# A change to a kernel

A Trainium2 kernel in raw Bass. Each change is traced through the code before it is run; then its result is given, and at the end why.

## The inputs

From the reference program:

~~~python
D_MODEL = 1024
BATCH = 1
SEQ = 256
DEPTH = 2
CHUNK = 64
N_MIXERS = 2
RMS_EPS = 1e-6
SWA_WINDOW = 128
SWA_CHUNKS = SWA_WINDOW // CHUNK
A_HEADS = 16
A_KV_HEADS = 4
A_GROUP = A_HEADS // A_KV_HEADS
A_HEAD_DIM = 64
A_Q_DIM = A_HEADS * A_HEAD_DIM
A_KV_DIM = A_KV_HEADS * A_HEAD_DIM
A_QKV_DIM = A_Q_DIM + 2 * A_KV_DIM
B_QK_HEADS = 8
B_V_HEADS = 16
B_HEAD_DIM = 128
B_QK_DIM = B_QK_HEADS * B_HEAD_DIM
B_V_DIM = B_V_HEADS * B_HEAD_DIM
B_CONV_DIM = 2 * B_QK_DIM + B_V_DIM
B_IN_DIM = B_CONV_DIM + B_V_DIM + 2 * B_V_HEADS
CONV_WIDTH = 4
D_FF_DENSE = 2816
N_EXPERTS = 8
TOP_K = 2
D_FF_EXPERT = 3584
kernel_name = 'hybrid_swa_sink_gdn_moe_trunk'
_drawn_inputs = setup_inputs
def setup_inputs(seed: int = 0) -> dict:
    key = jax.random.key(seed)
    ks = jax.random.split(key, 24)
    n_a = (DEPTH + 1) // 2
    n_b = DEPTH // 2
    f32 = jnp.float32
    def w(k, shape, fan_in):
        return jax.random.normal(k, shape, f32) * (fan_in ** -0.5)
    dt = jnp.exp(jax.random.uniform(ks[9], (n_b, B_V_HEADS), f32, np.log(1e-3), np.log(1e-1)))
    return {
        'x': jax.random.normal(ks[0], (BATCH, SEQ, D_MODEL), f32),
        'norm_g': 1.0 + 0.02 * jax.random.normal(ks[1], (DEPTH, 2, D_MODEL), f32),
        'final_norm_g': 1.0 + 0.02 * jax.random.normal(ks[2], (D_MODEL,), f32),
        'attn_w_qkv': w(ks[3], (n_a, D_MODEL, A_QKV_DIM), D_MODEL),
        'attn_b_qkv': 0.02 * jax.random.normal(ks[4], (n_a, A_QKV_DIM), f32),
        'attn_sinks': 0.5 * jax.random.normal(ks[5], (n_a, A_HEADS), f32),
        'attn_w_o': w(ks[6], (n_a, A_Q_DIM, D_MODEL), A_Q_DIM),
        'dn_w_in': w(ks[7], (n_b, D_MODEL, B_IN_DIM), D_MODEL),
        'dn_conv_w': w(ks[8], (n_b, CONV_WIDTH, B_CONV_DIM), CONV_WIDTH),
        'dn_a_log': jnp.log(jax.random.uniform(ks[10], (n_b, B_V_HEADS), f32, 1.0, 16.0)),
        'dn_dt_bias': dt + jnp.log(-jnp.expm1(-dt)),
        'dn_norm_g': 1.0 + 0.02 * jax.random.normal(ks[11], (n_b, B_HEAD_DIM), f32),
        'dn_w_o': w(ks[12], (n_b, B_V_DIM, D_MODEL), B_V_DIM),
        'ffn_w_gate': w(ks[13], (n_a, D_MODEL, D_FF_DENSE), D_MODEL),
        'ffn_w_up': w(ks[14], (n_a, D_MODEL, D_FF_DENSE), D_MODEL),
        'ffn_w_down': w(ks[15], (n_a, D_FF_DENSE, D_MODEL), D_FF_DENSE),
        'moe_w_router': w(ks[16], (n_b, D_MODEL, N_EXPERTS), D_MODEL),
        'moe_w_gate': w(ks[17], (n_b, N_EXPERTS, D_MODEL, D_FF_EXPERT), D_MODEL),
        'moe_w_up': w(ks[18], (n_b, N_EXPERTS, D_MODEL, D_FF_EXPERT), D_MODEL),
        'moe_w_down': w(ks[19], (n_b, N_EXPERTS, D_FF_EXPERT, D_MODEL), D_FF_EXPERT),
    }
def setup_inputs(seed=0):
    import zlib
    import numpy as np
    out = dict(_drawn_inputs(seed))
    spreads = {}
    factors = {}
    for name, (base, spread) in spreads.items():
        noise = np.random.default_rng([zlib.crc32(name.encode()), seed]).standard_normal(out[name].shape)
        drawn = base * np.exp(spread * noise) if base else spread * noise
        out[name] = jnp.asarray(drawn.astype(out[name].dtype))
    for name, factor in factors.items():
        out[name] = (out[name] * factor).astype(out[name].dtype)
    return out
~~~

## The kernel

This version passes the check below. Parts that the changes do not touch are left out, as marked.

~~~python
from contextlib import ExitStack
import numpy as np
import concourse.bass as bass
from concourse import mybir
ALU = mybir.AluOpType
ACT = mybir.ActivationFunctionType
F32 = mybir.dt.float32
F32R = mybir.dt.float32r
I32 = mybir.dt.int32
U32 = mybir.dt.uint32
AX_X = mybir.AxisListType.X
P = 128
SEQ = 256
TB = SEQ // P
D = 1024
KT = D // P
EPS = 1e-6
CHUNK = 64
NCH = SEQ // CHUNK
HEADS, KV_HEADS, HD = 16, 4, 64
QKV = (HEADS + 2 * KV_HEADS) * HD
# ... lines 22 to 27 stand in the diff
IN_DIM = 2 * QK_DIM + 2 * V_DIM + 2 * VH
NE = 8
FFE = 3584
ECH = FFE // 512
BIG = 1e30
PANEL = 2048
RAW, SPLIT = 6, 3
# ... lines 35 to 54 stand in the diff
    for name, a in parts.items():
        TABLE[name] = at
        at += P
        out.append(a.astype(np.float32))
    return np.ascontiguousarray(np.concatenate(out, axis=1))
def alibi():
    slope = np.exp2(-8.0 * np.arange(1, HEADS + 1, dtype=np.float32) / HEADS)
    dist = np.abs(np.arange(CHUNK)[:, None] + CHUNK - np.arange(2 * CHUNK)[None, :]).astype(np.float32)
    a = -(slope.reshape(PAIRS, 2, 1, 1) * dist).transpose(1, 2, 0, 3).reshape(P, PAIRS, 2 * CHUNK)
    first = a.copy()
    first[:, :, :CHUNK] = -BIG
    return np.ascontiguousarray(np.stack([first, a]).astype(np.float32).reshape(2, P, PAIRS * P))
def trunk(nc, x, norm_g, final_norm_g, w_qkv, b_qkv, sinks, w_o, w_in, conv_w, a_log, dt_bias, dn_norm_g,
# ... lines 68 to 70 left out
    bank = [b[:, :] for b in psum]
    base = (nc.sbuf_base + 63) // 64 * 64
    KB = 1024
    def at(name, n, kb, dt=F32, parts=P):
        return nc.alloc_sbuf_tensor_at(name, [parts, n], dt, offset=base + int(kb * KB))
    raw = at("raw", RAW * PANEL, 0)
    whi = at("whi", SPLIT * PANEL, 48, F32R)
    wlo = at("wlo", SPLIT * PANEL, 72, F32R)
# ... lines 79 to 85 stand in the diff
    squares = at("squares", TB * D, W0 + 4)[:, :].rearrange("p (b d) -> p b d", b=TB)
    qkv = at("qkv", TB * QKV, W0 + 12)[:, :].rearrange("p (b d) -> p b d", b=TB)
    qT = at("qT", HEADS * SEQ, W0 + 24)[0:HD, :].rearrange("p (n h q) -> p n h q", n=NCH, h=HEADS)
    kT = at("kT", KV_HEADS * (CHUNK + SEQ), W0 + 40)[0:HD, :].rearrange("p (h t) -> p h t", h=KV_HEADS)
    abias = at("abias", 2 * PAIRS * P, W0 + 45)[:, :].rearrange("p (n f) -> p n f", n=2)
    bqkv = at("bqkv", QKV, W0 + 53)
    sc = at("sc", 2 * PAIRS * P, W0 + 59)[:, :].rearrange("p (n f) -> p n f", n=2)
    pT = at("pT", PAIRS * P, W0 + 67)[:, :].rearrange("p (j c) -> p j c", j=PAIRS)
    vsh = at("vsh", 2 * 256, W0 + 71)[:, :].rearrange("p (n f) -> p n f", n=2)
    hhi = at("hhi", 512, W0 + 16, F32R)
    hlo = at("hlo", 512, W0 + 18, F32R)
    sil = at("sil", 512, W0 + 30)
    hid = at("hid", 512, W0 + 32)
    def eight(name, kb):
        return at(name, 8 * P, W0 + kb)[:, :].rearrange("p (n f) -> p n f", n=8)
    kbe, qdec, off0 = eight("kbe", 0), eight("qdec", 4), eight("off0", 8)
    oall = at("oall", TB * V_DIM, W0 + 12)[:, :].rearrange("p (b d) -> p b d", b=TB)
    prj_v = at("prj_v", TB * 512, W0 + 4)[:, :].rearrange("p (b d) -> p b d", b=TB)
    attnT, wT = eight("attnT", 28), eight("wT", 32)
    cvall = at("cvall", 8 * SEQ, W0 + 36)[:, :].rearrange("p (n f) -> p n f", n=8)
    qdecT, ktail = eight("qdecT", 36), eight("ktail", 40)
    qk = eight("qk", 44)
    vb = eight("vb", 48)
    qkT, off1 = eight("qkT", 52), eight("off1", 52)
    A = eight("A", 56)
    dT, T = eight("dT", 60), eight("T", 60)
    dA, TT = eight("dA", 64), eight("TT", 64)
    gm, Pm = eight("gm", 68), eight("Pm", 68)
    vnew = at("vnew", GH * BH, W0 + 0)[:, :].rearrange("p (h d) -> p h d", h=GH)
    osq = at("osq", 512, W0 + 8)
    otmp = at("otmp", 512, W0 + 10)
    h2hi = at("h2hi", TB * D, W0 + 0, F32R)[:, :].rearrange("p (b d) -> p b d", b=TB)
    h2lo = at("h2lo", TB * D, W0 + 8, F32R)[:, :].rearrange("p (b d) -> p b d", b=TB)
    sel = at("sel", TB * P, W0 + 20, F32R)[:, :].rearrange("p (b s) -> p b s", b=TB)
    selT = at("selT", TB * P, W0 + 21, F32R)
    yhi = at("yhi", D, W0 + 22, F32R)
    ylo = at("ylo", D, W0 + 26, F32R)
    hTf = at("hTf", KT * SEQ, W0 + 34)[:, :].rearrange("p (k t) -> p k t", k=KT)
    gain3 = at("gain3", D, W0 + 42)
    H3 = at("H3", TB * D, W0 + 46)[:, :].rearrange("p (b d) -> p b d", b=TB)
    small_at = [0]
    def small(n):
        a = par[:, small_at[0]:small_at[0] + n]
        small_at[0] += n
        return a
    ms, rs = small(2), small(2)
    halfneg = small(8)
    sink8 = small(8)
    mx, nm, es, ssum, rsum = ([small(8), small(8)] for _ in range(5))
    gcol = small(4 * KT)
    ba = small(TB * 2 * VH)
    sink16 = small(HEADS)
    convw = small(P)
    convw_v = convw.rearrange("p (w t) -> p w t", w=4)
# ... lines 140 to 146 stand in the diff
    topi = small(TB * NE)
    gt, e2, cnt = small(4), small(4), small(1)
    assert small_at[0] <= 964
    wba = at("wba", KT * 2 * VH, W0 + 72.0 - 1)
    npass = at("npass", 1, 131.8125, I32)
    ngain = at("ngain", BH, W0 + 72)
    cwrow = at("cwrow", P, 131.875)
    grow = at("grow", P, 132.875, parts=4 * KT)
    def tb_(name):
        return tabs[:, TABLE[name]:TABLE[name] + P]
    ident = tb_("ident")
    with ExitStack() as ctx:
        def sem(name):
            if name not in sems:
                sems[name] = ctx.enter_context(nc.semaphore(name))
            return sems[name]
# ... lines 163 to 188 left out
        P_IN = len(panels)
# ... lines 190 to 202 left out
        class Split:
            def __init__(self, one):
                self.one, self.n = one, 0
            def upto(self, n):
                while self.n <= min(n, P_MOE - 1):
                    self.one(self.n, self.n)
                    self.n += 1
        def chunk_panel(sp, it, c, i, src):
            sp.wait_ge(lo_ready, it * EP + c * 6 + (P_MOE + 10 - 12 + i - RAW + 1))
# ... lines 212 to 218 stand in the diff
            tile = (2 * g + t) if t < 2 else (8 + 2 * g + t - 2) if t < 4 else (16 + 4 * g + t - 4)
            return convw_v[:, w, tile:tile + 1]
        def group_part(g):
            return oall[:, :, g * 512:(g + 1) * 512]
        block = ctx.enter_context(nc.Block())
        @block.sync
        def _(sp):
            sp.dma_start(X, x[0].rearrange("(b p) d -> p b d", p=P)).then_inc(x_loaded, 16)
            sp.dma_start(tabs[:, :], tab).then_inc(tab_loaded, 16)
# ... lines 228 to 234 left out
            def upto(n0, n1):
                for n in range(n0, n1):
                    panel(n, panels[n][0], n - RAW + 1 if n >= RAW else None)
            upto(0, 2)
# ... lines 239 to 244 left out
            upto(2, P_WO)
            upto(P_WO, P_FFN + 3)
            sp.wait_ge(sem("x_ready"), 2)
            sp.dma_start(wba[:, :].rearrange("p (k n) -> p k n", k=KT),
                         w_in[:, IN_DIM - 2 * VH:].rearrange("(k p) n -> p k n", p=P)).then_inc(phase_b_params, 16)
            sp.dma_start(ngain[:, :], dn_norm_g.partition_broadcast(P)[:, 0]).then_inc(phase_b_params, 16)
            upto(P_FFN + 3, P_DNO)
            upto(P_DNO, P_DNO + 3)
            sp.wait_ge(sem("o_done"), TB * GROUPS)
            sp.dma_start(gain3[:, :], norm_g[1, 1:2, :].partition_broadcast(P)[:, 0]).then_inc(gain_loaded, 16)
            upto(P_DNO + 3, P_MOE)
# ... lines 256 to 276 left out
            def body(e, it):
# ... lines 278 to 281 left out
                with sp.Fori(2, ECH) as c:
                    for i, w in enumerate((e_gate, e_gate, e_up, e_up)):
# ... lines 284 to 302 left out
        def _(pool):
            pool.memset(halfneg, -0.5).then_inc(sem("pool_const"), 1)
            pool.wait_ge(sem("pool_const"), 1)
            def rsqrt(dst, src, n, asked, count, scale):
                pool.wait_ge(sem(asked), count)
                pool.tensor_scalar(src, src, scale, EPS, ALU.mult, ALU.add).then_inc(sem("mean_ready"), 1)
                powers[0] += 1
                pool.wait_ge(sem("mean_ready"), powers[0])
                pool.tensor_tensor(dst, src, halfneg[:, 0:n], ALU.pow).then_inc(sem("rs_ready"), 1)
            powers = [0]
# ... lines 313 to 319 stand in the diff
                rsqrt(rs, ms, 2, "ms_ready", m + 1, 1.0 / D)
            pool.wait_ge(sem("gate_dve"), 2)
            spread_g(0)
            for g in range(GROUPS):
                rsqrt(r8, ss8, 8, "sq_ready", 3 * g + 1, 1.0)
                pool.wait_ge(sem("qkn_ready"), g + 1)
                for src0, dst, fac in ((0, qdec, egc), (2, kbe, ebeta), (2, ktail, etail)):
                    for b in range(TB):
                        s_ = qk[:, 4 * b + src0:4 * b + src0 + 2, :].unsqueeze(2).broadcast_to([P, 2, 2, P])
                        f_ = fac[:, b * VH + g * GH:b * VH + g * GH + GH].rearrange("p (k r) -> p k r", r=2)
                        f_ = f_.unsqueeze(3).broadcast_to([P, 2, 2, P])
                        d_ = dst[:, 4 * b:4 * b + 4, :].rearrange("p (k r) f -> p k r f", r=2)
# ... lines 332 to 341 stand in the diff
                for b in range(TB):
                    z_ = oall[:, b, g * 512:(g + 1) * 512].rearrange("p (h d) -> p h d", h=GH)
# ... lines 344 to 350 stand in the diff
            for m in range(2):
                rsqrt(rs, ms, 2, "ms_ready", 4 + m, 1.0 / D)
        @block.scalar
        def _(act):
            chain = [0]
            def link(i):
                chain[0] += 1
                i.then_inc(sem("act_chain"), 1)
                act.wait_ge(sem("act_chain"), chain[0])
            def hi(n, v):
# ... lines 361 to 363 left out
                act.copy(slot(whi, n, SPLIT), slot(raw, n, RAW)).then_inc(hi_ready, 1)
            hi_panels = Split(hi)
            def split_hi(norm):
# ... lines 367 to 372 left out
                for b in range(TB):
                    i = act.activation(squares[:, b, :], X[:, b, :], ACT.Square, accum_out=ms[:, b:b + 1])
# ... lines 375 to 378 left out
            hi_panels.upto(P_WO - 1)
            act.wait_ge(sem("qkv_ready"), 3)
            act.copy(vsh[HD:P, 0, :], qkv[0:HD, 0, QKV - 256:])
            act.copy(vsh[0:HD, 1, :], qkv[HD:P, 0, QKV - 256:])
            act.copy(vsh[HD:P, 1, :], qkv[0:HD, 1, QKV - 256:]).then_inc(sem("vsh_ready"), 1)
            for f in range(10):
                act.wait_ge(sem("head_psum"), f + 1)
                if f < 2:
                    src = bank[f % 4][0:HD, :].rearrange("p (h t) -> p h t", h=2)
                    dst = kT[:, 2 * f:2 * f + 2, CHUNK:]
                else:
                    src = bank[f % 4][0:HD, :].rearrange("p (h n q) -> p h n q", h=2, n=NCH)
                    dst = qT[:, :, 2 * f - 4:2 * f - 2, :].rearrange("p n h q -> p h n q")
                act.copy(dst, src).then_inc(sem("head_sb"), 1)
            hi_panels.upto(P_WO + 2)
# ... lines 394 to 400 left out
            def probs_T(n):
# ... lines 402 to 404 left out
                for h in range(2):
                    i = act.copy(pT[:, 4 * h:4 * h + 4, :], bank[h].rearrange("p (j c) -> p j c", j=4))
                i.then_inc(sem("pT_ready"), 1)
            def attended_hi(n):
                act.wait_ge(sem("oT_psum"), n + 1)
                o_ = bank[2 + n % 2].rearrange("p (j t) -> p j t", j=PAIRS)
                act.copy(xhi[:, :].rearrange("p (j t) -> p j t", j=PAIRS)[:, :, n * CHUNK:(n + 1) * CHUNK], o_)\
                    .then_inc(sem("oThi_ready"), 1)
            exps(0)
            for n in range(NCH):
                if n + 1 < NCH:
# ... lines 416 to 419 left out
            attended_hi(NCH - 1)
            hi_panels.upto(P_FFN + 2)
            split_hi(1)
            act.wait_ge(sem("rs_ready"), 2)
            for c in range(FCH + 1):
                if c < FCH:
                    up = P_FFN + (3 * c if c else 1)
                    hi_panels.upto(up + 2)
# ... lines 428 to 431 left out
                    hi_panels.upto(up + (3 if c else 2))
                    act.wait_ge(sem("hidT_psum"), c + 1)
                    act.copy(hhi[:, :], bank[2]).then_inc(sem("hhi_ready"), 1)
            hi_panels.upto(P_IN + 2)
            split_hi(2)
            act.wait_ge(sem("rs_ready"), 3)
            act.wait_ge(phase_b_params, 32)
            act.copy(hhi[:, 0:256], wba[:, :]).then_inc(sem("wba_hi"), 1)
            act.wait_ge(loads, 96)
            act.activation(alog, alog, ACT.Exp)
            act.wait_ge(sem("ba_ready"), 1)
            act.activation(beta.rearrange("p (b h) -> p b h", b=TB),
                           ba.rearrange("p (b n) -> p b n", b=TB)[:, :, 0:VH], ACT.Exp, scale=-1.0)\
                .then_inc(sem("gate_act"), 1)
            act.wait_ge(sem("gate_dve"), 1)
            link(act.activation(sb_, sb_, ACT.Exp, scale=-1.0))
# ... lines 448 to 454 stand in the diff
                act.activation(etail, etail, ACT.Exp).then_inc(sem("gate_act"), 1)
            def four(n):
                return bank[n].rearrange("p (n f) -> p n f", n=4)
            def projected(g, part):
# ... lines 459 to 467 left out
            for part in range(2):
                hi_panels.upto(P_IN + 2 * part + 3)
                projected(0, part)
                hi_panels.upto(P_IN + 2 * part + 4)
                if part == 0:
                    gate_sums()
            for g in range(GROUPS):
                nxt = P_IN + 6 * (g + 1)
                more = g + 1 < GROUPS
# ... lines 477 to 481 left out
                hi_panels.upto(nxt + 2)
# ... lines 483 to 485 left out
                for n in range(8):
                    i = act.activation(qkT[:, n, :], bank[4 + n // 4][:, n % 4 * P:(n % 4 + 1) * P], ACT.Square,
                                       accum_out=ss8[:, n:n + 1])
                i.then_inc(sem("sq_ready"), 1)
                for b in range(TB):
                    i = act.copy(qk[:, 4 * b:4 * b + 4, :], four(4 + b))
# ... lines 492 to 494 left out
                if more:
                    projected(g + 1, 0)
                act.wait_ge(sem("dec_ready"), g + 1)
                act.activation(dA, dA, ACT.Exp, scale=-1.0)
                act.activation(dT, dT, ACT.Exp).then_inc(sem("decay_ready"), 1)
                act.wait_ge(sem("qkT_psum"), g + 1)
                for b in range(TB):
                    i = act.copy(qkT[:, 4 * b:4 * b + 4, :], four(b))
                i.then_inc(sem("qkT_ready"), 1)
                act.wait_ge(sem("qdT_psum"), g + 1)
                for b in range(TB):
                    i = act.copy(qdecT[:, 4 * b:4 * b + 4, :], four(4 + b))
                i.then_inc(sem("qdT_ready"), 1)
                for b in range(TB):
                    act.wait_ge(sem("TT0_psum"), 2 * g + b + 1)
# ... lines 510 to 522 stand in the diff
                    if more:
                        if lv == 2:
                            projected(g + 1, 1)
                        hi_panels.upto(nxt + SPLIT_AFTER[lv])
                act.wait_ge(sem("wT_psum"), g + 1)
# ... lines 528 to 549 stand in the diff
                if f >= 4:
                    act.wait_ge(panel_used, P_DNO + f - 4 + 1)
                act.copy(xhi[:, (f % 4) * 512:(f % 4 + 1) * 512], bank[f % 4]).then_inc(sem("onhi_ready"), 1)
                hi_panels.upto(P_DNO + f + 2)
            hi_panels.upto(P_MOE - 1)
            act.wait_ge(sem("h_ready"), 1)
            act.copy(h2hi, H3).then_inc(sem("h2hi_ready"), 1)
            for j in range(4):
                act.wait_ge(sem("hT_psum"), 13 + j)
                act.copy(hTf[:, 2 * j:2 * j + 2, :], bank[j].rearrange("p (k t) -> p k t", k=2)).then_inc(sem("hTf_ready"), 1)
            act.wait_ge(sem("route_dve"), 1)
            act.activation(e2[:, 0:2], e2[:, 0:2], ACT.Exp).then_inc(sem("route_act"), 1)
            act.wait_ge(sem("npass_ready"), 1)
            passes = act.value_load(npass[0:1, 0:1], min_val=1, max_val=2)
            def ehi(it, local, more=0):
                n = P_MOE + local
                act.wait_ge(landed[n % RAW], it * (16 * EP // RAW) + more * 16 + 16 * (n // RAW + 1))
                act.wait_ge(panel_used, it * EP + more * 6 + (n - SPLIT + 1))
                act.copy(slot(whi, n, SPLIT), slot(raw, n, RAW)).then_inc(hi_ready, 1)
            def silu(it, local, more=0):
                act.wait_ge(panel_used, it * EP + more * 6 + (P_MOE + local + 1))
                act.activation(sil[:, :], bank[0], ACT.Silu).then_inc(sem("esil_ready"), 1)
            def hidden_hi(u):
                act.wait_ge(sem("ehT_psum"), u + 1)
                act.copy(hhi[:, :], bank[2]).then_inc(sem("ehhi_ready"), 1)
            def gathered_hi(done):
                for h in range(2):
                    act.wait_ge(sem("gath_psum"), done + (h + 1))
                    act.copy(xhi[:, h * 512:(h + 1) * 512], bank[6 + h]).then_inc(sem("gxhi_ready"), 1)
            def output_hi(it):
                act.wait_ge(panel_used, it * EP + P_MOE)
                for h in range(2):
                    i = act.copy(yhi[:, h * 512:(h + 1) * 512], bank[3 + h])
# ... lines 583 to 585 left out
            with act.Fori(0, passes) as q:
                with act.Fori(0, NE) as e:
# ... lines 588 to 596 left out
                    act.copy(selT[:, :], bank[6][:, 0:256]).then_inc(sem("selT_ready"), 1)
# ... lines 598 to 619 left out
        def _(dve):
            chain = [0]
            def link(i):
                chain[0] += 1
                i.then_inc(sem("dve_chain"), 1)
                dve.wait_ge(sem("dve_chain"), chain[0])
# ... lines 626 to 629 left out
            lo_panels = Split(lo)
            def norm(n, g_, h_):
# ... lines 632 to 636 left out
                dve.wait_ge(sem("rs_ready"), n + 1 + 3 * GROUPS)
# ... lines 638 to 669 left out
            for c in range(3):
                lo_panels.upto(min(2 * c + 3, P_WO - 1))
                dve.wait_ge(panel_used, 2 * c + 2)
                dve.wait_ge(sem("rs_ready"), 1)
# ... lines 674 to 739 left out
            dve.wait_ge(sem("rs_ready"), 3)
# ... lines 741 to 755 left out
            dve.scalar_tensor_tensor(out=two(g32), in0=two(sb_), scalar=-1.0, in1=twice(alog),
                                     op0=ALU.mult, op1=ALU.mult).then_inc(sem("gate_dve"), 1)
# ... lines 758 to 763 left out
            for g in range(GROUPS):
                nxt = P_IN + 6 * (g + 1)
                more = g + 1 < GROUPS
                for half in range(2):
                    for w in (2, 1, 0):
                        s_ = 3 - w
                        for t in range(4 * half, 4 * half + 4):
                            if w == 2:
                                dve.wait_ge(sem("tap_ready"), 8 * g + t // 2 * 2 + 2)
                            i = dve.scalar_tensor_tensor(out=cvall[:, t, s_:], in0=conv_src(t)[:, 0:SEQ - s_],
                                                         scalar=tap(g, t, w), in1=cvall[:, t, s_:], op0=ALU.mult, op1=ALU.add)
                        if w:
                            link(i)
                    i.then_inc(sem("conv_ready"), 1)
                lo_panels.upto(nxt + 2)
                dve.wait_ge(sem("R_psum"), g + 1)
                for n in range(8):
                    b, h = divmod(n, GH)
                    col = gc[:, b * VH + g * GH + h:b * VH + g * GH + h + 1]
                    r_ = bank[b][:, h * P:(h + 1) * P]
                    dve.scalar_tensor_tensor(out=dA[:, n, :], in0=r_, scalar=col, in1=tb_("off_strict"),
                                             op0=ALU.subtract, op1=ALU.add)
                    i = dve.scalar_tensor_tensor(out=dT[:, n, :], in0=r_, scalar=col, in1=tb_("off_upper"),
# ... lines 787 to 789 left out
                for b in range(TB):
                    be = beta[:, b * VH + g * GH:b * VH + g * GH + GH].unsqueeze(2).broadcast_to([P, GH, P])
                    i = dve.tensor_tensor(vb[:, 4 * b:4 * b + 4, :], bank[2 + b].rearrange("p (n f) -> p n f", n=4), be, ALU.mult)
                i.then_inc(sem("vb_ready"), 1)
                dve.wait_ge(sem("qk_ready"), g + 1)
                dve.wait_ge(sem("rs_ready"), 3 + 3 * g + 1)
                r3 = r8.rearrange("p (b n) -> p b n", b=TB)
                link(dve.tensor_scalar(r3[:, :, 0:2], r3[:, :, 0:2], BH ** -0.5, None, ALU.mult))
                dve.tensor_tensor(qk, qk, r8.unsqueeze(2).broadcast_to([P, 8, P]), ALU.mult).then_inc(sem("qkn_ready"), 1)
                dve.wait_ge(sem("decay_ready"), g + 1)
                dve.wait_ge(sem("kk_psum"), g + 1)
                for n in range(8):
                    b, h = divmod(n, GH)
                    kk = bank[2 + b].rearrange("p (k m f) -> p k m f", k=2, m=2)[:, h // 2]
                    dve.scalar_tensor_tensor(out=A[:, n, :], in0=kk[:, 1, :], scalar=beta[:, b * VH + g * GH + h:b * VH + g * GH + h + 1],
                                             in1=dA[:, n, :], op0=ALU.mult, op1=ALU.mult)
                    i = dve.tensor_tensor(attnT[:, n, :], kk[:, 0, :], dT[:, n, :], ALU.mult)
                i.then_inc(sem("A_ready"), 1)
                dve.wait_ge(sem("A_ready"), g + 1)
                link(dve.tensor_tensor(T, A, tb_("level0").unsqueeze(1).broadcast_to([P, 8, P]), ALU.mult))
# ... lines 810 to 817 stand in the diff
                        dve.tensor_tensor(t_, t_, bank[4 + b].rearrange("p (n f) -> p n f", n=4), ALU.subtract)\
# ... lines 819 to 847 stand in the diff
                s_ = slice((f % 4) * 512, (f % 4 + 1) * 512)
                dve.tensor_tensor(xlo[:, s_], bank[f % 4], xhi[:, s_].bitcast(F32), ALU.subtract).then_inc(sem("onlo_ready"), 1)
                lo_panels.upto(P_DNO + f + 2)
            lo_panels.upto(P_MOE - 1)
            add_y(P_MOE)
# ... lines 853 to 857 left out
            link(dve.tensor_copy(lg, bank[4][:, 0:TB * NE]))
# ... lines 859 to 861 left out
            link(i)
            for b in range(TB):
                i = dve.max_index(topu[:, b * NE:(b + 1) * NE], top[:, b * NE:(b + 1) * NE], lg[:, b * NE:(b + 1) * NE])
            link(i)
            link(dve.tensor_copy(tmp8, topu))
# ... lines 867 to 869 left out
            for b in range(TB):
                dve.tensor_scalar(oh1[:, b * NE:(b + 1) * NE], tb_("iota")[:, 0:NE], i3[:, b, 0:1], None, ALU.is_equal)
                i = dve.tensor_scalar(oh2[:, b * NE:(b + 1) * NE], tb_("iota")[:, 0:NE], i3[:, b, 1:2], None, ALU.is_equal)
            link(i)
            dve.tensor_tensor(msk, oh1, oh2, ALU.add).then_inc(sem("route_dve"), 1)
            dve.wait_ge(sem("route_act"), 1)
            link(dve.tensor_scalar(gt[:, 0:2], e2[:, 0:2], 1.0, None, ALU.add))
            link(dve.reciprocal(gt[:, 0:2], gt[:, 0:2]))
            link(dve.tensor_tensor(gt[:, 2:4], gt[:, 0:2], e2[:, 0:2], ALU.mult))
            for b in range(TB):
                s_ = slice(b * NE, (b + 1) * NE)
                i = dve.tensor_scalar(cmb[:, b, 1:], oh1[:, s_], gt[:, b:b + 1], None, ALU.mult)
            link(i)
            for b in range(TB):
                s_ = slice(b * NE, (b + 1) * NE)
                i = dve.scalar_tensor_tensor(out=cmb[:, b, 1:], in0=oh2[:, s_], scalar=gt[:, 2 + b:3 + b], in1=cmb[:, b, 1:],
                                             op0=ALU.mult, op1=ALU.add)
            link(i)
# ... lines 888 to 900 left out
            def elo(it, local, more=0):
                n = P_MOE + local
                dve.wait_ge(hi_ready, it * EP + more * 6 + (n + 1))
                dve.tensor_tensor(slot(wlo, n, SPLIT), slot(raw, n, RAW), slot(whi, n, SPLIT).bitcast(F32),
                                  ALU.subtract).then_inc(lo_ready, 1)
            def hidden(u):
                dve.wait_ge(sem("esil_ready"), u + 1)
                dve.tensor_tensor(hid[:, :], bank[1], sil[:, :], ALU.mult).then_inc(sem("ehid_ready"), 1)
# ... lines 909 to 927 left out
            def add_output(it, weight, k):
# ... lines 929 to 932 left out
                dve.scalar_tensor_tensor(out=s_, in0=bank[5 + k % 3], scalar=weight(b), in1=s_,
                                         op0=ALU.mult, op1=ALU.add).then_inc(sem("acc_added"), 1)
# ... lines 935 to 940 left out
            with dve.Fori(0, passes) as q:
# ... lines 942 to 975 left out
                dve.tensor_scalar(pos, pos, -float(P), None, ALU.add).then_inc(sem("pos_moved"), 1)
# ... lines 977 to 984 left out
        def _(pe):
# ... lines 986 to 1046 left out
            for f in range(10):
                if f >= 4:
                    pe.wait_ge(sem("head_sb"), f - 3)
                for m in range(2):
                    col = (HEADS + 2 * f + m) * HD if f < 2 else (2 * f - 4 + m) * HD
# ... lines 1052 to 1057 left out
            def scores(n_):
                if n_ >= 2:
                    pe.wait_ge(sem("max_ready"), n_ - 1)
                for j in range(PAIRS):
                    o_ = bank[4 + 2 * (n_ % 2) + j // 4][:, j % 4 * P:(j % 4 + 1) * P]
# ... lines 1063 to 1070 left out
            def attend(c):
# ... lines 1072 to 1075 left out
                for kv in range(KV_HEADS):
                    v_ = qkv[:, c // 2, QKV - 256 + kv * HD:QKV - 256 + (kv + 1) * HD] if c % 2 else \
# ... lines 1078 to 1084 left out
            for c in range(NCH):
                probs_T(c)
                if c + 2 < NCH:
                    scores(c + 2)
                attend(c)
            pe.wait_ge(sem("oTlo_ready"), NCH)
# ... lines 1091 to 1094 left out
            def hT(k, b):
                s_ = slice(k * SEQ + b * P, k * SEQ + (b + 1) * P)
# ... lines 1097 to 1114 left out
            for b in range(TB):
                o_ = bank[4][:, b * 32:(b + 1) * 32]
                for k in range(KT):
                    a_, l_ = xT(k, b)
                    s_ = slice(k * 32, (k + 1) * 32)
                    pe.matmul(o_, a_, hhi[:, s_], start=k == 0, stop=False)
                    pe.matmul(o_, a_, hlo[:, s_], start=False, stop=False)
                    i = pe.matmul(o_, l_, hhi[:, s_], start=False, stop=k == KT - 1)
# ... lines 1123 to 1129 stand in the diff
                m, b = divmod(i, 2)
                nn = P_IN + 6 * g + m
                if i == 0 and g:
                    pe.wait_ge(sem("z_ready"), g)
                if i == 4:
                    pe.wait_ge(sem("prj_qk_ready"), g + 1)
                if i == 8:
                    pe.wait_ge(sem("prj_v_ready"), g + 1)
                if b == 0:
                    use(nn)
                if m < 2:
                    for k in range(KT):
                        i_ = triple(bank[6 + b][:, m * 256:(m + 1) * 256], *xT(k, b), nn, slice(k * 256, (k + 1) * 256),
                                    k == 0, k == KT - 1)
                else:
                    for k in range(4):
                        kt = m % 2 * 4 + k
                        i_ = triple(bank[6 + b], *xT(kt, b), nn, slice(k * 512, (k + 1) * 512), kt == 0, kt == KT - 1)
                if b == 1:
                    i_.then_inc(panel_used, 1)
            for i in range(12):
                project(0, i)
# ... lines 1152 to 1154 left out
            for g in range(GROUPS):
                more = g + 1 < GROUPS
# ... lines 1157 to 1164 left out
                if g:
                    pe.wait_ge(sem("o_done"), TB * g)
                for b in range(TB):
                    i = pe.matmul(bank[b], tb_("ones"), gm[:, 4 * b:4 * b + 4, :], start=True, stop=True)
                i.then_inc(sem("R_psum"), 1)
                for half in range(2):
                    if more:
                        project(g + 1, 2 * half)
                        project(g + 1, 2 * half + 1)
# ... lines 1174 to 1179 left out
                if more:
                    project(g + 1, 4)
# ... lines 1182 to 1187 left out
                if more:
                    project(g + 1, 5)
# ... lines 1190 to 1199 left out
                    i = pe.transpose(bank[4 + m // 4][:, m % 4 * P:(m % 4 + 1) * P], qdec[:, m, :], ident)
                i.then_inc(sem("qdT_psum"), 1)
                pe.wait_ge(sem("T0_ready"), g + 1)
                for b in range(TB):
                    for h in range(GH):
# ... lines 1205 to 1212 stand in the diff
                        if lv == 1:
                            pe.wait_ge(sem("TT0_ready"), 2 * g + b + 1)
                        else:
                            pe.wait_ge(sem("TT_ready"), 2 * (u - 1) + b + 1)
                        for h in range(GH):
                            i = pe.matmul(bank[2 + b][:, h * P:(h + 1) * P], o[:, 4 * b + h, :], TT[:, 4 * b + h, :],
                                          start=True, stop=True)
                        i.then_inc(sem("P_psum"), 1)
                    if more:
                        project(g + 1, 5 + lv)
# ... lines 1223 to 1275 stand in the diff
                    if f >= 4:
                        pe.wait_ge(sem("onlo_ready"), f - 3)
                    for kk in range(2):
                        for b in range(TB):
                            k = 2 * f + kk
                            i = pe.transpose(bank[f % 4][:, kk * SEQ + b * P:kk * SEQ + (b + 1) * P],
                                             oall[:, b, k * P:(k + 1) * P], ident)
# ... lines 1283 to 1294 left out
            pe.matmul(bank[5][:, 0:NE], tb_("tri"), msk[:, 0:NE], start=True, stop=True)
            pe.matmul(bank[5][:, NE:2 * NE], tb_("ones"), msk[:, 0:NE], start=True, stop=False)
            pe.matmul(bank[5][:, NE:2 * NE], tb_("tri"), msk[:, NE:2 * NE], start=False, stop=True)
            pe.matmul(bank[5][:, 2 * NE:3 * NE], tb_("ones"), msk[:, 0:NE], start=True, stop=False)
            pe.matmul(bank[5][:, 2 * NE:3 * NE], tb_("ones"), msk[:, NE:2 * NE], start=False, stop=True)\
# ... lines 1300 to 1305 left out
            def gate_up(it, local, more, u):
                for m in range(4):
                    nn = P_MOE + local + m
                    pe.wait_ge(lo_ready, it * EP + more * 6 + (nn + 1))
                    for k in range(4):
                        kt = m % 2 * 4 + k
                        i = triple(bank[m // 2], *gxT(kt), nn, slice(k * 512, (k + 1) * 512), kt == 0, kt == KT - 1)
                    i.then_inc(panel_used, 1)
            def down(it, local, more, u, first, last):
                pe.wait_ge(sem("ehlo_ready"), u + 1)
                for m in range(2):
                    nn = P_MOE + local + m
                    pe.wait_ge(lo_ready, it * EP + more * 6 + (nn + 1))
# ... lines 1319 to 1329 left out
            def gather(tokens):
                pe.wait_ge(sem("sel_ready"), tokens + 1)
                for h in range(2):
                    for k in range(4):
                        o_ = bank[6 + h][:, k * P:(k + 1) * P]
# ... lines 1335 to 1407 left out
~~~

## The check

Each version is built for the chip and then run in the instruction-level simulator with its race detector on. The run must end, and the outputs must be finite and agree with the reference within bounds. A version can fail by a data race, a semaphore race, a deadlock, NaN or inf, wrong values, a read of memory that it has not written, or a refusal by the build. The simulator fills memory that was never written with NaN and refuses most reads of bytes that still belong to an earlier tile. The race detector takes semaphore waits and drains, with what follows from them, as order. Queue order serves between TensorE's matmuls and transposes, except in the row-tile case below; on another engine it does not order a compute instruction's write after an earlier compute instruction's read, whatever the distance. It also counts as data races, when nothing orders them, two engines on one PSUM bank and 32-partition quadrant, reads included; two matmuls from different row tiles of one tiling mode into one bank and quadrant; and two Pool instructions in which different Q7 cores both read or both write the same 16 partitions, the cores being counted from each operand's start partition. A wait on an engine's compute instruction covers its earlier compute instructions. Most reads of SBUF or PSUM bytes last written under another tensor's name are refused, padding included.

## Change 1, to the kernel above

~~~diff
--- before.py
+++ after.py
@@ -22,6 +22,7 @@
 PAIRS = HEADS // 2
 DFF = 2816
 QK_DIM, V_DIM, BH = 1024, 2048, 128
+LEVELS = 7
 VH = 16
 GROUPS = 4
 GH = VH // GROUPS
@@ -35,20 +36,15 @@
 TABLE = {}
 def table():
     i, j = np.arange(P)[:, None], np.arange(P)[None, :]
-    same = i // CHUNK == j // CHUNK
     parts = {
         "ident": i == j,
-        "cum": same & (i <= j),
-        "chunk": same,
-        "first": (i < CHUNK) & (j >= 0),
-        "second": (i >= CHUNK) & (j >= 0),
-        "off_strict": np.where(same & (i > j), 0.0, BIG),
-        "off_upper": np.where(same & (i <= j), 0.0, BIG),
+        "off_strict": np.where(i > j, 0.0, BIG),
+        "off_upper": np.where(i <= j, 0.0, BIG),
         "tri": i <= j,
         "ones": (i >= 0) & (j >= 0),
         "iota": j + 0 * i,
     }
-    for n in range(6):
+    for n in range(LEVELS):
         s = 1 << n
         parts[f"level{n}"] = (i // (2 * s) == j // (2 * s)) & (i // s % 2 == 1) & (j // s % 2 == 0)
     at, out = 0, []
@@ -79,7 +75,7 @@
     xhi = at("xhi", 2048, 96, F32R)
     xlo = at("xlo", 2048, 104, F32R)
     X = at("X", TB * D, 112)[:, :].rearrange("p (b d) -> p b d", b=TB)
-    tabs = at("tabs", 16 * P, 120)
+    tabs = at("tabs", 13 * P, 120)
     par = at("par", 964, 128)
     S = at("S", GH * BH, 131.875)[:, :].rearrange("p (h d) -> p h d", h=GH)
     W0 = 133.875
@@ -140,7 +136,6 @@
     alog, dtb = small(VH), small(VH)
     wr = small(KT * NE)
     g32, beta, gc, egc, ebeta, etail, sa, sb_ = (small(2 * VH) for _ in range(8))
-    egl = small(4 * VH)
     r8, ss8 = small(8), small(8)
     lg, top, oh1, oh2, tmp8, msk = (small(TB * NE) for _ in range(6))
     pos, cmb = (small(TB * (NE + 1)).rearrange("p (b e) -> p b e", b=TB) for _ in range(2))
@@ -212,7 +207,7 @@
             n = P_MOE + 10 + i
             sp.dma_start(slot(raw, n, RAW).rearrange("p (k n) -> p k n", k=src.shape[1] // P),
                          src.rearrange("a (k p) n -> p (a k) n", p=P)).then_inc(landed[n % RAW], 16)
-        SPLIT_AFTER = (3, 4, 5, 6, 6, 7)
+        SPLIT_AFTER = (3, 4, 5, 6, 6, 7, 7)
         def conv_src(t):
             return bank[(4, 5, 2, 3)[t // 2]][:, t % 2 * SEQ:(t % 2 + 1) * SEQ]
         def tap(g, t, w):
@@ -313,7 +308,7 @@
             def spread_g(g):
                 for b in range(TB):
                     f_ = g32[:, b * VH + g * GH:b * VH + g * GH + GH].unsqueeze(2).broadcast_to([P, GH, P])
-                    c_ = tb_("cum").unsqueeze(1).broadcast_to([P, GH, P])
+                    c_ = tb_("tri").unsqueeze(1).broadcast_to([P, GH, P])
                     i = pool.tensor_tensor(gm[:, 4 * b:4 * b + 4, :], c_, f_, ALU.mult)
                 i.then_inc(sem("gm_ready"), 1)
             for m in range(3):
@@ -332,10 +327,10 @@
                         i = pool.tensor_tensor(d_, s_, f_, ALU.mult)
                     i.then_inc(sem("scaled"), 1)
                 pool.wait_ge(sem("A_ready"), g + 1)
-                for lv in range(1, 6):
+                for lv in range(1, LEVELS):
                     o = off0 if lv % 2 else off1
                     if lv >= 3:
-                        pool.wait_ge(sem("P_psum"), (g * 5 + lv - 2) * 2)
+                        pool.wait_ge(sem("P_psum"), (g * (LEVELS - 1) + lv - 2) * 2)
                     m_ = tb_(f"level{lv}").unsqueeze(1).broadcast_to([P, 8, P])
                     pool.tensor_tensor(o, A, m_, ALU.mult).then_inc(sem("off_ready"), 1)
                 pool.wait_ge(sem("z_ready"), g + 1)
@@ -344,7 +339,7 @@
                     i = pool.tensor_tensor(z_, z_, ngain[:, :].unsqueeze(1).broadcast_to([P, GH, BH]), ALU.mult)
                 i.then_inc(sem("zg_ready"), 1)
                 if g + 1 < GROUPS:
-                    pool.wait_ge(sem("dTT_psum"), 2 * (5 * g + 5))
+                    pool.wait_ge(sem("dTT_psum"), 2 * (LEVELS - 1) * (g + 1))
                     spread_g(g + 1)
                 for b in range(TB):
                     rsqrt(r8[:, 0:4], ss8[:, 0:4], 4, "sq_ready", 3 * g + 2 + b, 1.0 / BH)
@@ -448,7 +443,6 @@
             act.activation(sb_, sb_, ACT.Ln, bias=1.0).then_inc(sem("gate_act"), 1)
             def gate_sums():
                 act.wait_ge(sem("gsum_psum"), 1)
-                act.activation(egl, bank[5][:, 64:128], ACT.Exp)
                 act.activation(egc, bank[5][:, 0:32], ACT.Exp)
                 act.copy(gc, bank[5][:, 0:32]).then_inc(sem("gate_act"), 1)
                 act.wait_ge(sem("gate_dve"), 3)
@@ -510,13 +504,13 @@
                     act.copy(TT[:, 4 * b:4 * b + 4, :], four(b)).then_inc(sem("TT0_ready"), 1)
                 if more:
                     hi_panels.upto(nxt + SPLIT_AFTER[0])
-                for lv in range(1, 6):
-                    u = g * 5 + lv - 1
+                for lv in range(1, LEVELS):
+                    u = g * (LEVELS - 1) + lv - 1
                     for b in range(TB):
                         act.wait_ge(sem("P_psum"), 2 * u + b + 1)
                         act.copy(Pm[:, 4 * b:4 * b + 4, :], four(2 + b)).then_inc(sem("P_ready"), 1)
-                    if lv < 5:
-                        v_ = g * 4 + lv - 1
+                    if lv < LEVELS - 1:
+                        v_ = g * (LEVELS - 2) + lv - 1
                         for b in range(TB):
                             act.wait_ge(sem("T_psum"), 2 * v_ + b + 1)
                             act.copy(T[:, 4 * b:4 * b + 4, :], four(b)).then_inc(sem("T_ready"), 1)
@@ -528,22 +522,18 @@
                 for b in range(TB):
                     i = act.copy(wT[:, 4 * b:4 * b + 4, :], four(4 + b))
                 i.then_inc(sem("wT_ready"), 1)
-                for n in range(NCH):
-                    r0 = n % 2 * CHUNK
-                    act.wait_ge(sem("v_psum"), g * NCH + n + 1)
-                    act.copy(vnew[r0:r0 + CHUNK, :, :], bank[2][r0:r0 + CHUNK, :].rearrange("p (h d) -> p h d", h=GH))\
-                        .then_inc(sem("v_ready"), 1)
-                    if n % 2:
-                        b = n // 2
-                        act.wait_ge(sem("o_psum"), g * TB + b + 1)
-                        if b:
-                            act.wait_ge(sem("rs_ready"), 3 + 3 * g + 2)
-                        for h in range(GH):
-                            i = act.activation(osq[:, h * P:(h + 1) * P], bank[b][:, h * P:(h + 1) * P], ACT.Square,
-                                               accum_out=ss8[:, h:h + 1])
-                        i.then_inc(sem("sq_ready"), 1)
-                        if more:
-                            hi_panels.upto(nxt + 7 + b)
+                for b in range(TB):
+                    act.wait_ge(sem("v_psum"), g * TB + b + 1)
+                    act.copy(vnew, bank[2].rearrange("p (h d) -> p h d", h=GH)).then_inc(sem("v_ready"), 1)
+                    act.wait_ge(sem("o_psum"), g * TB + b + 1)
+                    if b:
+                        act.wait_ge(sem("rs_ready"), 3 + 3 * g + 2)
+                    for h in range(GH):
+                        i = act.activation(osq[:, h * P:(h + 1) * P], bank[b][:, h * P:(h + 1) * P], ACT.Square,
+                                           accum_out=ss8[:, h:h + 1])
+                    i.then_inc(sem("sq_ready"), 1)
+                    if more:
+                        hi_panels.upto(nxt + 7 + b)
             hi_panels.upto(P_DNO + 2)
             for f in range(8):
                 act.wait_ge(sem("on_psum"), f + 1)
@@ -810,8 +800,8 @@
                 dve.tensor_tensor(T, ident.unsqueeze(1).broadcast_to([P, 8, P]), T, ALU.subtract).then_inc(sem("T0_ready"), 1)
                 if more:
                     lo_panels.upto(nxt + SPLIT_AFTER[0])
-                for lv in range(1, 6):
-                    u = g * 5 + lv - 1
+                for lv in range(1, LEVELS):
+                    u = g * (LEVELS - 1) + lv - 1
                     for b in range(TB):
                         dve.wait_ge(sem("dTT_psum"), 2 * u + b + 1)
                         t_ = TT[:, 4 * b:4 * b + 4, :]
@@ -819,29 +809,19 @@
                             .then_inc(sem("TT_ready"), 1)
                     if more:
                         lo_panels.upto(nxt + SPLIT_AFTER[lv])
-                for n in range(NCH):
-                    b = n // 2
-                    if n < NCH - 1:
-                        dve.wait_ge(sem("s_psum"), g * (NCH - 1) + n + 1)
-                        for h in range(GH):
-                            ps = bank[3][:, h * P:(h + 1) * P]
-                            if n == 0:
-                                i = dve.tensor_copy(S[:, h, :], ps)
-                            else:
-                                col = (n % 2) * 2 * VH + (n // 2) * VH + g * GH + h
-                                i = dve.scalar_tensor_tensor(out=S[:, h, :], in0=S[:, h, :], scalar=egl[:, col:col + 1],
-                                                             in1=ps, op0=ALU.mult, op1=ALU.add)
-                        i.then_inc(sem("S_ready"), 1)
-                    if n % 2:
-                        dve.wait_ge(sem("rs_ready"), 3 + 3 * g + 2 + b)
-                        o3 = otmp[:, :].rearrange("p (h d) -> p h d", h=GH)
-                        link(dve.tensor_tensor(o3, bank[b].rearrange("p (h d) -> p h d", h=GH),
-                                               r8[:, 0:4].unsqueeze(2).broadcast_to([P, GH, BH]), ALU.mult))
-                        z_ = oall[:, b, g * 512:(g + 1) * 512]
-                        dve.wait_ge(sem("zg_ready"), g + 1)
-                        dve.tensor_tensor(z_, z_, otmp[:, :], ALU.mult).then_inc(sem("o_done"), 1)
-                        if more:
-                            lo_panels.upto(nxt + 7 + b)
+                for b in range(TB):
+                    if b == 0:
+                        dve.wait_ge(sem("s_psum"), g + 1)
+                        dve.tensor_copy(S, bank[3].rearrange("p (h d) -> p h d", h=GH)).then_inc(sem("S_ready"), 1)
+                    dve.wait_ge(sem("rs_ready"), 3 + 3 * g + 2 + b)
+                    o3 = otmp[:, :].rearrange("p (h d) -> p h d", h=GH)
+                    link(dve.tensor_tensor(o3, bank[b].rearrange("p (h d) -> p h d", h=GH),
+                                           r8[:, 0:4].unsqueeze(2).broadcast_to([P, GH, BH]), ALU.mult))
+                    z_ = oall[:, b, g * 512:(g + 1) * 512]
+                    dve.wait_ge(sem("zg_ready"), g + 1)
+                    dve.tensor_tensor(z_, z_, otmp[:, :], ALU.mult).then_inc(sem("o_done"), 1)
+                    if more:
+                        lo_panels.upto(nxt + 7 + b)
             lo_panels.upto(P_DNO + 2)
             for f in range(8):
                 dve.wait_ge(sem("onhi_ready"), f + 1)
@@ -1123,7 +1103,7 @@
             i.then_inc(sem("ba_psum"), 1)
             def gate_sums():
                 pe.wait_ge(sem("gate_dve"), 2)
-                for m, name in enumerate(("cum", "chunk", "first", "second")):
+                for m, name in enumerate(("tri", "ones")):
                     i = pe.matmul(bank[5][:, m * 32:(m + 1) * 32], tb_(name), g32, start=True, stop=True)
                 i.then_inc(sem("gsum_psum"), 1)
             def project(g, i):
@@ -1205,8 +1185,8 @@
                         i = pe.transpose(bank[b][:, h * P:(h + 1) * P], T[:, 4 * b + h, :], ident)
                     i.then_inc(sem("TT0_psum"), 1)
                 pe.wait_ge(sem("qdT_ready"), g + 1)
-                for lv in range(1, 6):
-                    u = g * 5 + lv - 1
+                for lv in range(1, LEVELS):
+                    u = g * (LEVELS - 1) + lv - 1
                     o = off0 if lv % 2 else off1
                     pe.wait_ge(sem("off_ready"), u + 1)
                     for b in range(TB):
@@ -1223,53 +1203,44 @@
                     for b in range(TB):
                         pe.wait_ge(sem("P_ready"), 2 * u + b + 1)
                         if lv > 1:
-                            pe.wait_ge(sem("T_ready"), 2 * (g * 4 + lv - 2) + b + 1)
+                            pe.wait_ge(sem("T_ready"), 2 * (g * (LEVELS - 2) + lv - 2) + b + 1)
                         for h in range(GH):
                             i = pe.matmul(bank[4 + b][:, h * P:(h + 1) * P], T[:, 4 * b + h, :], Pm[:, 4 * b + h, :],
                                           start=True, stop=True)
                         i.then_inc(sem("dTT_psum"), 1)
-                    if lv < 5:
+                    if lv < LEVELS - 1:
                         for b in range(TB):
                             pe.wait_ge(sem("TT_ready"), 2 * u + b + 1)
                             for h in range(GH):
                                 i = pe.transpose(bank[b][:, h * P:(h + 1) * P], TT[:, 4 * b + h, :], ident)
                             i.then_inc(sem("T_psum"), 1)
-                pe.wait_ge(sem("TT_ready"), 2 * (g * 5 + 5))
+                pe.wait_ge(sem("TT_ready"), 2 * (LEVELS - 1) * (g + 1))
                 pe.wait_ge(sem("scaled"), 3 * g + 3)
                 pe.wait_ge(sem("vb_ready"), g + 1)
                 for m in range(8):
                     i = pe.matmul(bank[4 + m // 4][:, m % 4 * P:(m % 4 + 1) * P], kbe[:, m, :], TT[:, m, :], start=True, stop=True)
                 i.then_inc(sem("wT_psum"), 1)
-                for c in range(NCH):
-                    b, r0 = c // 2, c % 2 * CHUNK
-                    rr = slice(r0, r0 + CHUNK)
-                    if c == 0:
-                        pe.wait_ge(sem("wT_ready"), g + 1)
-                    else:
-                        pe.wait_ge(sem("S_ready"), g * (NCH - 1) + c)
+                for b in range(TB):
+                    pe.wait_ge(*((sem("S_ready"), g + 1) if b else (sem("wT_ready"), g + 1)))
                     for h in range(GH):
-                        o_ = bank[2][rr, h * P:(h + 1) * P]
+                        o_ = bank[2][:, h * P:(h + 1) * P]
                         m = 4 * b + h
-                        i = pe.matmul(o_, TT[:, m, rr], vb[:, m, :], start=True, stop=c == 0)
-                        if c:
-                            i = pe.matmul(o_, wT[:, m, rr], S[:, h, :], start=False, stop=True)
+                        i = pe.matmul(o_, TT[:, m, :], vb[:, m, :], start=True, stop=b == 0)
+                        if b:
+                            i = pe.matmul(o_, wT[:, m, :], S[:, h, :], start=False, stop=True)
                     i.then_inc(sem("v_psum"), 1)
-                    if more and c == 0:
-                        project(g + 1, 11)
-                    pe.wait_ge(sem("v_ready"), g * NCH + c + 1)
+                    pe.wait_ge(sem("v_ready"), g * TB + b + 1)
+                    if b == 0:
+                        for h in range(GH):
+                            i = pe.matmul(bank[3][:, h * P:(h + 1) * P], ktail[:, h, :], vnew[:, h, :], start=True, stop=True)
+                        i.then_inc(sem("s_psum"), 1)
                     for h in range(GH):
-                        o_ = bank[b][rr, h * P:(h + 1) * P]
+                        o_ = bank[b][:, h * P:(h + 1) * P]
                         m = 4 * b + h
-                        i = pe.matmul(o_, attnT[rr, m, rr], vnew[rr, h, :], start=True, stop=c == 0)
-                        if c:
-                            i = pe.matmul(o_, qdecT[:, m, rr], S[:, h, :], start=False, stop=True)
-                    if c % 2:
-                        i.then_inc(sem("o_psum"), 1)
-                    if c < NCH - 1:
-                        for h in range(GH):
-                            i = pe.matmul(bank[3][:, h * P:(h + 1) * P], ktail[rr, 4 * b + h, :], vnew[rr, h, :],
-                                          start=True, stop=True)
-                        i.then_inc(sem("s_psum"), 1)
+                        i = pe.matmul(o_, attnT[:, m, :], vnew[:, h, :], start=True, stop=b == 0)
+                        if b:
+                            i = pe.matmul(o_, qdecT[:, m, :], S[:, h, :], start=False, stop=True)
+                    i.then_inc(sem("o_psum"), 1)
             pe.wait_ge(sem("o_done"), TB * GROUPS)
             for f in range(8 + 1):
                 if f < 8:
~~~

### Trace

1. The hunks in order.
   - `LEVELS = 7` is added.
   - `table()` drops `cum`, `chunk`, `first` and `second`. Its masks now span all 128 tokens and `level6` is added.
   - `tabs` shrinks to 13*P, and `egl` is removed.
   - `SPLIT_AFTER` gains a seventh entry.
   - Pool: `spread_g` uses `tri`, the level loop runs to 6, and the `P_psum` and `dTT_psum` counts are rescaled.
   - ACT: the `egl` Exp goes, the level loop is rescaled, and the four-chunk loop becomes a two-block loop over `vnew`, bank 2 and banks 0/1.
   - DVE: the level loop is rescaled, and the four-step state loop becomes two blocks with one `S` copy from bank 3.
   - PE: `gate_sums` has two matmuls, the level loop is rescaled, `project(g + 1, 11)` leaves the chunk loop, and the recurrence is 128 wide.

2. Tables. The names are ident, off_strict, off_upper, tri, ones and iota, which is 6, plus level0 to level6, giving 13. `tabs` holds 13*128 columns, so they match. `gate_sums` fills bank 5 columns 0:32 and 32:64. The printed reads, `egc` and `gc`, use 0:32. The lines computing `etail` from the rest are left out and stay unjudged.

3. Is panel half 11 lost? `project(g + 1, 5 + lv)` now runs for lv 1 to 6, giving i = 6 to 11. Half 11 moves to lv 6 and is issued once. `SPLIT_AFTER[6]` = 7 repeats index 5, so `upto` does nothing there. Panel nxt+8 at b = 1 needs nxt+5 used, and half 11 has been issued by then. This closes.

4. Level counts. `P_psum` and `dTT_psum` rise by 12 per group, while `T_psum` and `T_ready` rise by 10.
   - g=0, lv=1: u=0, ACT waits P_psum 1 and 2, and v_=0.
   - g=1, lv=3: u=8. Pool waits P_psum (6+1)*2 = 14, meaning both level-1 products of group 1, the last readers of `off0`.
   - g=1, lv=6: PE waits T_ready 2*(5+4)+b+1 = 19 and 20, the last ones of ten per group over two groups.
   - Pool's dTT_psum wait at g=0 is 12, the group's total.

   All counts agree. Level 6 uses `off1`, which shares bytes with `qkT`. ACT's lv-6 `P_psum` waits cover those reads before ACT writes `qkT` for the next group.

5. PSUM in the new recurrence.
   - Bank 2: the last `Pm` copies are covered by `P_ready` on PE. PE's b=1 products follow the v_ready of b=0.
   - Bank 3: PE writes after `P_ready`, DVE copies after `s_psum` g+1, and PE passes `S_ready` g+1 at b=1.
   - Banks 0/1: the lv-5 transposes are read by ACT before `T_ready`, which PE waits for at lv 6.

   Each head's start/stop pair completes before the next head starts, so clearing `has_written` in the bank costs no sum; the Trainium skill's PSUM page says only bits are cleared and the data stays. These close.

6. `vnew` reuse. ACT rewrites it at b=1 after `o_psum` g*2+1, which PE issues after both b=0 reads (`ktail` and `attnT`). The first `vnew` write lands on `kbe`, whose last reader is the wT product before `v_psum`. This closes.

7. Does every wait that the removed loop supplied survive? `r8[:, 0:4]` is written by Pool for each b and read by DVE for each b. Pool's lines are
   `for b in range(TB):` / `rsqrt(r8[:, 0:4], ss8[:, 0:4], 4, "sq_ready", 3 * g + 2 + b, 1.0 / BH)`.
   Pool waits on nothing of DVE there directly. Hunk positions show no line between this rsqrt and the following loop.

   For g=0, b=1 Pool waits sq_ready 3, then mean_ready, its own increment, and writes `r8`. DVE's b=0 read is the `tensor_tensor` with `r8[:, 0:4].unsqueeze(2)`. Must that read be finished before Pool's write?

8. Following sq_ready 3 backwards in the new code. ACT posts it after the b=1 squares, having waited v_psum 2, o_psum 2 and rs_ready 5. The rs_ready 5 is Pool's own b=0 result. PE posts v_psum 2 after `S_ready` 1. DVE posts `S_ready` 1 on the bank-3 copy:
   `dve.tensor_copy(S, bank[3]...).then_inc(sem("S_ready"), 1)`,
   which stands before DVE's `rs_ready` wait and before its read of `r8`. A wait on a compute instruction covers it and its engine's earlier compute ones, never a later one. So nothing on the path reaches the read.

9. In the old code PE's chunk 3 waited `S_ready` 3, posted at n = 2, after DVE's n = 1 block had read `r8`. That wait ordered the read before ACT's second sq_ready, hence before Pool's write. The new loop has one `S_ready` per group, placed ahead of the read.

   Could another edge remain? DVE's `link` increments `dve_chain`, which only DVE is shown waiting on. `o_done` is waited by PE only in the next group and after the last. ACT's `hi_panels.upto(nxt+7)` at b=0 copies nothing, since lv 5 reached it. At g = 3 there is no panel work at all. So Pool's b=1 `pow` and DVE's b=0 read of `r8` are unordered in every group.

10. `otmp` lost the same order. DVE at b=0 reads it in `dve.tensor_tensor(z_, z_, otmp[:, :], ALU.mult)` with an `o_done` increment, and at b=1 writes it again. Between them DVE waits only rs_ready 6, whose chain through Pool, ACT and PE comes back to `S_ready` 1, before that read. By the check, DVE queue order does not order a write after an earlier read. This is a second open pair; formerly the n = 2 `S_ready` closed it.

11. Other buffers. `ss8` at b=1 is guarded by ACT's rs_ready 3+3g+2. `S` is rewritten next group after PE's o matmuls, through `o_psum`, ACT, Pool and DVE's own rs_ready wait at b=1. `osq` is ACT's scratch, with no read; its rewrite at b=1 is covered by the same rs_ready wait.

12. Weighing. The counts, tables and PSUM banks close. The `r8` write by Pool against DVE's read, and the `otmp` rewrite, are unordered from the first group on every schedule, since order is judged by waits and not by timing. Wrong values from a late DVE read are only possible; the missing order is certain. The forecast is a data race.

Verdict before the run: it fails with a data race (chance of passing: 4 in 100).

### Result

The version failed with a data race.

~~~text
RaceCondition: Single-core race (core 0)
WRITE(par_56) without proper synchronization with prior op READ(par_56) which is DVE instruction #262, but this WRITE is only synchronized with DVE instructions through #261.
Prior Instruction I-2324 : DVE TensorTensor wait:S[rs_ready]>=5 out=[dt.float32@otmp_94_set:[[512, 128], [1, 512]]] in=[dt.float32@bank0_set:[[512, 128], [1, 512]], dt.float32@par_56_set+692:[[964, 128], [1, 4], [0, 128]]] op=AluOpType.mult  update:S[dve_chain]++1
Current Instruction I-623 :  PL TensorTensor wait:S[mean_ready]>=6 out=[dt.float32@par_56_set+692:[[964, 128], [1, 4]]] in=[dt.float32@par_56_set+700:[[964, 128], [1, 4]], dt.float32@par_56_set+4:[[964, 128], [1, 4]]] op=AluOpType.pow  update:S[rs_ready]++1
~~~

## Trying a fix

Steps 7 to 9 found this fault. The WRITE, I-623, is Pool's b=1 `pow` of group 0 (`mean_ready` 6) into `par_56` at +692, which is `r8`. The READ, DVE #262 behind `rs_ready` 5, is the b=0 multiply; #261 fits the `S` copy. Step 10's `otmp` pair shares the cause. A Pool wait on b=0's `o_done` must close both.

~~~diff
--- before.py
+++ after.py
@@ -343,4 +343,6 @@
                     spread_g(g + 1)
                 for b in range(TB):
+                    if b:
+                        pool.wait_ge(sem("o_done"), TB * g + b)
                     rsqrt(r8[:, 0:4], ss8[:, 0:4], 4, "sq_ready", 3 * g + 2 + b, 1.0 / BH)
             for m in range(2):
~~~

`o_done` reaches 2g+1 on the multiply that reads `otmp`, after the `r8` read. Pool then writes `r8`, and its `rs_ready` carries that order to DVE's b=1 `otmp` write. The b=0 multiply needs only Pool's earlier `zg_ready` and `rs_ready`, so no cycle forms. The next `o_done` increment comes after Pool's wait, so the count is safe. No buffer is added. What remains is a fault behind this one, or in left-out lines; a pass is likely. Chance of passing: 88 in 100.

The patched version passed the check.

The pass confirms that the wait on `o_done` removes the reported pair. It does not test the `otmp` order alone, and the patched version was not run on a chip. The patch cures the fault: the missing edge is now in the code. It gives up an overlap: Pool's b=1 scaling of `ss8`, which needs no such order, also waits for DVE's b=0 block.

## Why change 1 failed

A wait on a compute instruction's increment covers that instruction and its engine's earlier compute ones, never a later one; that rule is the check's. Before the change, the `S_ready` increment at n=2 stood after the first block's reads of `r8` and `otmp`, and PE's last chunk waited for it.

The Trainium skill's architecture page calls the engines independent and unsynchronized access to the same memory a real hazard, so a chip is exposed: a late DVE read could scale block 0 with block 1's factors. No chip run shows it.

The trace in hindsight. The forecast was right, by the real cause, and steps 8 and 9, which decided it, hold. The message settles the `r8` pair alone. Step 10's `otmp` pair is not in it; the patched version orders both pairs with one wait, so a fault from `otmp` by itself stays likely, not run. Step 2 left the `etail` lines unjudged. Step 7 inferred adjacency from hunk positions; the printed kernel bears it out, since old lines 344 to 350 all stand in the hunk and `for m in range(2):` follows.

To carry over. When a loop is shortened and its per-trip semaphore increments become one, check for each scratch buffer reused between trips whether some wait ahead of the rewrite still covers the last read of the earlier trip. The surviving increment does so only where it stands on that read or after it; a wait on another semaphore serves as well.
